# A change to a kernel

A Trainium2 kernel in raw Bass. Each change is traced through the code before it is run; then its result is given, and at the end why.

## The inputs

From the reference program:

~~~python
D_MODEL = 1024
BATCH = 1
SEQ = 256
DEPTH = 2
GRID_W = 64
CTX_LEN = 256
N_MIXERS = 4
HEAD_DIM = 64
ATTN_SCALE = HEAD_DIM ** -0.5
ROPE_THETA = 10000.0
NORM_EPS = 1e-6
Q_BLOCK = 128
N_MOD = 6
DA_HEADS = D_MODEL // (2 * HEAD_DIM)
NA_HEADS = D_MODEL // HEAD_DIM
NA_ROWS_MAX = 8
NA_COLS = 16
LRU_WIDTH = D_MODEL
LRU_BLOCK = 256
LRU_BLOCKS = LRU_WIDTH // LRU_BLOCK
LRU_CONV = 4
LRU_C = 8.0
GQA_Q_HEADS = D_MODEL // HEAD_DIM
GQA_KV_HEADS = GQA_Q_HEADS // 4
D_FF = 4 * D_MODEL
N_FOX = 6
N_DSA = 5
N_SB = 5
N_IDX_HEADS = 8
IDX_DIM = 64
TOPK_MAX = 256
N_MEM = 256
N_CA_HEADS = 4
CA_HEAD_DIM = 128
D_FF_2 = 2816
N_BRANCH = 3
HALF_STEP = 0.5
FGATE_BIAS_OFFSET = 3.0
FOX_W = N_FOX * HEAD_DIM
DSA_W = N_DSA * HEAD_DIM
SB_W = N_SB * HEAD_DIM
CA_W = N_CA_HEADS * CA_HEAD_DIM
IN_SPLITS = (3 * FOX_W, N_FOX, 3 * DSA_W, N_IDX_HEADS * IDX_DIM, IDX_DIM, N_IDX_HEADS, 3 * SB_W, N_BRANCH * D_MODEL)
_drawn_inputs = setup_inputs
def setup_inputs(seed=0):
    out = dict(first_inputs(seed))
    for name, value in second_inputs(seed + 1).items():
        if name != "x":
            out[name + "_2"] = value
    return out
def setup_inputs(seed=0):
    import zlib
    import numpy as np
    out = dict(_drawn_inputs(seed))
    spreads = {}
    factors = {'norm1_g': 6.374,
     'norm2_g': 3.005,
     'a_q_norm_g': 8.0,
     'a_k_norm_g': 8.0,
     'a_lambda_q1': 4.54,
     'a_lambda_k1': 5.833,
     'a_lambda_q2': 4.504,
     'a_lambda_k2': 5.464,
     'a_subln_g': 5.749,
     'b_q_norm_g': 8.0,
     'b_k_norm_g': 8.0,
     'b_rpb': 8.0,
     'ffn1_norm_2': 4.157,
     'mix_norm_2': 2.883,
     'b_fgate_2': 49.704,
     'ca_norm_2': 8.0,
     'mem_norm_2': 8.0,
     'ffn2_norm_2': 5.457,
     'final_norm_2': 7.895}
    for name, (base, spread) in spreads.items():
        noise = np.random.default_rng([zlib.crc32(name.encode()), seed]).standard_normal(out[name].shape)
        drawn = base * np.exp(spread * noise) if base else spread * noise
        out[name] = jnp.asarray(drawn.astype(out[name].dtype))
    for name, factor in factors.items():
        out[name] = (out[name] * factor).astype(out[name].dtype)
    return out
~~~

## The kernel

This version passes the check below. Parts that the changes do not touch are left out, as marked.

~~~python
import math
from contextlib import ExitStack
import numpy as np
import concourse.bass as bass
from concourse import mybir
F32 = mybir.dt.float32
F32R = mybir.dt.float32r
I32 = mybir.dt.int32
ALU = mybir.AluOpType
ACT = mybir.ActivationFunctionType
AXIS = mybir.AxisListType
P = 128
D = 1024
KT = D // P
S = 256
CTX = slice(0, S)
LAT = slice(S, 2 * S)
ALL = slice(0, 2 * S)
DEPTH = 2
# ... lines 20 to 51 left out
RING = 3
SPLIT = 2
# ... lines 54 to 69 left out
def constant_pack():
    parts = []
    def put(name, a):
        full = np.zeros((P, a.shape[1]), np.float32)
# ... lines 74 to 119 left out
class Pool:
    def __init__(self, banks, full, free):
        self.banks, self.full, self.free = banks, full, free
        self.n, self.emptied, self.where, self.otherwise = 0, 0, {}, set()
# ... lines 124 to 128 left out
    def take(self, key):
        assert key not in self.where, key
        t = self.where[key] = self.n
        self.n += 1
        at = self.following()
        self.order.append(at)
        self.left_out = 0
        self.last[at] = t
        return self.banks[at]
    def taken_by(self, key):
        return self.banks[self.order[self.where[key]]]
    def taken_at(self, key):
        return self.banks[self.order[self.where[key]]]
    def taken(self):
        return self.last.get(self.following(), -1) + 1
    def nth(self, key):
        return self.where[key] + 1
    def bank(self, key):
        t = self.where[key]
# ... lines 148 to 152 left out
    def emptied_otherwise(self, key):
        self.otherwise.add(self.where[key])
# ... lines 155 to 157 left out
    def more(self, sem, n=1):
        self.count[sem.name] = self.count.get(sem.name, 0) + n
        return self.count[sem.name]
# ... lines 161 to 195 left out
def modulation_step(i):
    places = (0, 1, 3, 5, 6)
    n = QK_MOD + i // 8 * 5 + (places.index(i % 8) if i % 8 in places else -99)
# ... lines 199 to 201 left out
MOD_FOLDED = {0: 1, 18: 2, 34: 3}
MOD_ADDED = {2: 1, 23: 2, 36: 3}
def modulation_group(n):
    return next((g, n - first) for g, (first, count) in enumerate(MOD_GROUPS) if first <= n < first + count)
# ... lines 206 to 212 stand in the diff
    with ctx:
        start = (nc.sbuf_base + 31) // 32 * 32
        here, where = [start], {}
        ctx.enter_context(nc.sbuf_tensor("arena", [P, ARENA // 4], F32))
        def over(name, shape, at, dt=F32):
            where[name] = at
            return nc.alloc_sbuf_tensor_at(name, shape, dt, offset=at)
        def place(name, shape, dt=F32):
            t = over(name, shape, here[0], dt)
            here[0] += (4 * int(np.prod(shape[1:])) + 31) // 32 * 32
            assert here[0] <= start + ARENA, name
            return t
        sems = {}
        def sem(name):
# ... lines 227 to 236 stand in the diff
        HID2 = over("HID2", [P, 2, FF2 // P, S], where["BIG"], F32R)
        HID2h, HID2l = HID2[:, 0, :, :], HID2[:, 1, :, :]
        ring = place("ring", [P, RING, SLOT])
        Wh = place("Wh", [P, SPLIT, SLOT], F32R)
        Wl = place("Wl", [P, SPLIT, SLOT], F32R)
        con = place("con", [P, CONST_W])
        cols = place("cols", [P, N_ROWS])
        MOD = place("MOD", [P, DEPTH, N_MOD * KT, 2])
        AM = place("AM", [P, 2, KT, 2])
        gq = place("gq", [P, 6])
        lamt = place("lamt", [P, 8])
        bfg = place("bfg", [P, DEPTH, N_FOX])
        RS = place("RS", [P, 2 * S])
        RM = place("RM", [P, S])
        XQ = place("XQ", [P, 2, 2 * S])
        T12 = place("T12", [P, 2, S])
        T1, T2 = T12[:, 0, :], T12[:, 1, :]
        NT = T12[:, :, :].rearrange("p a b -> p (a b)")
        Lb = place("Lb", [P, 4, 512])
        Pb = place("Pb", [P, 6, 512])
        PT = place("PT", [P, 2, 512])
        TMP = place("TMP", [P, 2, 512])
        SQ = place("SQ", [P, 2, 512])
        RQ = place("RQ", [P, 2, 512])
        mx = place("mx", [P, 2, 4])
        nm = place("nm", [P, 2, 2])
        rs = place("rs", [P, 3, 2])
        rr = place("rr", [P, 3, 2])
        scalars = where["Lb"] + 4 * 2 * 512
        lsum = over("lsum", [P, 3, 2, 4], scalars)
        osum = over("osum", [P, 3, 4], scalars + 96)
        omean = over("omean", [P, 2, 4], scalars + 160)
        oroot = over("oroot", [P, 2, 4], scalars + 192)
        otmp = over("otmp", [P, 4], scalars + 224)
        score = XQ
        nkeep = RQ[:, 1, :].rearrange("p (t k) -> p t k", k=S)
        work = RQ[:, 0, 0:S]
        top8 = place("top8", [P, 8])
        wix = place("wix", [P, 2, N_IDX])
        fg = place("fg", [P, 2, N_FOX])
        fgw = place("fgw", [P, 2, P])
        fga = place("fga", [P, 2, N_FOX])
        def squares(k):
            return Pb[:, k, :] if k < 6 else Lb[:, k - 6, :]
# ... lines 281 to 290 left out
        posi = over("posi", [P, S], where["BIG"] + 4 * 12032, I32)
# ... lines 292 to 297 left out
        bias = [BIG[:, 2048:4096], BIG[:, 12288:14336], HTf[:, 4:8, :], Oa[:, 4:8, :]]
# ... lines 299 to 318 left out
        def quarter(t, j):
            return t[:, j // 2, j % 2 * S:(j % 2 + 1) * S]
# ... lines 321 to 333 left out
        X_AT, MEM_AT = 8, 0
# ... lines 335 to 340 left out
        v_full, v_free = sem("v_full"), sem("v_free")
        A, V = Pool(pa, a_full, a_free), Pool(pv, v_full, v_free)
# ... lines 343 to 369 left out
        sum_ready = sem("sum_ready")
# ... lines 371 to 398 left out
        ch_rounded = sem("ch_rounded")
        cl_ready = sem("cl_ready")
        ix_used = sem("ix_used")
        ch_ready = sem("ch_ready")
# ... lines 403 to 408 stand in the diff
        m_ready = sem("m_ready")
        m_two = sem("m_two")
        z_log = sem("z_log")
        z_one = sem("z_one")
# ... lines 413 to 462 left out
        def ffn_weights(gu, down):
            w = gu.rearrange("(t p) (s n) -> p t s n", p=P, s=2)
# ... lines 465 to 470 left out
        def head_out(w, heads, last=slice(0, HEAD)):
            full = heads // 2
# ... lines 473 to 557 left out
        for name, key in (("norm1", "norm1_g"), ("norm2", "norm2_g"), ("bmod", "b_mod"), ("ffn1", "ffn1_norm_2"),
                          ("mix", "mix_norm_2"), ("ca", "ca_norm_2"), ("mem", "mem_norm_2"), ("ffn2", "ffn2_norm_2"),
                          ("subln", "a_subln_g")):
            put_rows(name, I[key].rearrange("l (k p) -> (l k) p", p=P))
        put_rows("final", I["final_norm_2"].rearrange("(k p) -> k p", p=P))
        for name, key in (("aq", "a_q_norm_g"), ("ak", "a_k_norm_g"), ("bq", "b_q_norm_g"), ("bk", "b_k_norm_g")):
# ... lines 564 to 572 left out
        def _(pe):
            seen = Seen()
            state = {"block": 0, "raw": 0, "split": 0, "used": 0}
            def mm(o, lhsT, rhs, start, stop, full=None):
                m = nc.tensor.matmul(o, lhsT=lhsT, rhs=rhs, start=start, stop=stop)
                if full is not None:
                    m.then_inc(full, 1)
            def turn(o, x, full=None):
                m = nc.tensor.transpose(o, x, C("ident"))
                if full is not None:
                    m.then_inc(full, 1)
# ... lines 584 to 603 left out
            def group3(pool, key, o, pairs, ready=False):
                if pool.taken():
                    pe.wait_ge(pool.free, pool.taken())
                bank = pool.take(key)
                for i, (a, b) in enumerate(pairs):
                    if ready:
                        pe.wait_ge(lo_ready, seen.more(lo_ready))
                    m = passes(o(bank), a, b, i == 0, i == len(pairs) - 1)
                m.then_inc(pool.full, 1)
            def group(pool, key, o, pairs):
                if pool.taken():
                    pe.wait_ge(pool.free, pool.taken())
# ... lines 616 to 623 left out
            def hx(k):
                return quarter(HTh, X_AT + k), quarter(HTl, X_AT + k)
            def quarters(at, rows=lambda k: slice(0, P)):
                return lambda k: (quarter(HTh, at(k))[rows(k), :], quarter(HTl, at(k))[rows(k), :])
            def linear(pool, key, n0, offsets, x, N, ready=False, rows=lambda k: slice(0, P), tile_ready=lo_ready,
# ... lines 629 to 631 left out
                def weight(k, c, m=P):
                    return wh[rows(k), k, c:c + m], wl[rows(k), k, c:c + m]
# ... lines 634 to 641 left out
            def side_by_side(keys, N, tiles, weight, x, tile_ready=lo_ready, between=lambda k: None):
                banks = []
                for pool, key in keys:
                    if pool.taken():
                        pe.wait_ge(pool.free, pool.taken())
                    banks.append(pool.take(key))
                for k in range(tiles):
# ... lines 649 to 651 left out
                    for j, (pool, key) in enumerate(keys):
                        m = passes(banks[j][:, 0:N], weight(k, j), x(k), k == 0, k == tiles - 1)
                        if k == tiles - 1:
                            m.then_inc(pool.full, 1)
# ... lines 656 to 659 left out
            def values_half(keys, toks, n, r, between={}):
                wh, wl = split_slot()
                for t, (pool, key) in enumerate(keys):
                    if t in between:
                        between[t]()
                    if r == 0:
                        if pool.taken():
                            pe.wait_ge(pool.free, pool.taken())
# ... lines 668 to 678 left out
                    if r:
                        m.then_inc(pool.full, 1)
# ... lines 681 to 690 left out
            def norm(key, tcols):
                N = tcols.stop - tcols.start
                if key in POOLED:
                    group(A, key, lambda b: b[:, 0:N],
                          [(C("ones")[:, 0:P], squares(0)[:, 0:N],
                            lambda: pe.wait_ge(sum_ready, seen.more(sum_ready, KT - 2))),
                           (C("ones")[:, 0:P], squares(KT - 1)[:, 0:N],
                            lambda: pe.wait_ge(sq_ready, seen.more(sq_ready, KT)))])
                else:
                    group(A, key, lambda b: b[:, 0:N],
                          [(C("ones")[:, 0:P], squares(k)[:, 0:N], lambda: pe.wait_ge(sq_ready, seen.more(sq_ready)))
# ... lines 702 to 713 left out
            def turn_rows(key, rows):
# ... lines 715 to 718 left out
                m.then_inc(v_full, 1)
# ... lines 720 to 876 left out
            def first_layer(i):
# ... lines 878 to 883 left out
                for j in range(order + 2):
                    if j < order:
# ... lines 886 to 890 left out
                        def weight(k, f):
                            return wh[:, k, f * P:(f + 1) * P], wl[:, k, f * P:(f + 1) * P]
# ... lines 893 to 920 left out
                if i == 0:
                    pe.wait_ge(q_ready, seen.more(q_ready, order))
                    todo = units("diff")
                    for pool, key in value_tiles(i, 1)[-2:]:
                        pe.wait_ge(pool.free, pool.nth(key))
# ... lines 926 to 934 left out
                    N, tc = 512, ALL
# ... lines 936 to 939 left out
                else:
                    pe.wait_ge(qn_ready, seen.more(qn_ready, order))
                    for pool, key in value_tiles(i, 1)[-2:]:
                        pe.wait_ge(pool.free, pool.nth(key))
                    near_attention(("att", i))
                    pe.wait_ge(v_free, V.nth((("att", i), "O", len(NEAR_STEPS) - 1)))
                    N, tc = S, LAT
                    src = quarters(lambda k: O_AT["near"] + k)
                for n in range(4):
                    if n == 0 and i == 0:
                        linear(V, ("o", i), 0, (0, P), src, N, True, tile_ready=None, between=head_done)
                    else:
                        linear(V, ("o", i), 2 * n, (0, P), src, N)
# ... lines 953 to 955 left out
                norm(("n2", i), tc)
                for c in range(FF1 // P // CHUNK + 1):
                    if i == DEPTH - 1 and c == MEMORY_CHUNK:
                        pe.wait_ge(mem_in, 16)
                        turn_in("m", memtok, 2)
                    if i == DEPTH - 1 and c == MEMORY_CHUNK + 1:
                        norm(("nm",), CTX)
                    if c < FF1 // P // CHUNK:
                        for j in range(0, CHUNK, 2):
                            linear(A, ("up", i), c * CHUNK + j, (0, P), ht(tc), N, c == 0 and j == 0)
                    if c:
                        pe.wait_ge(lo_ready, seen.more(lo_ready, CHUNK))
                        hid = (c - 1) % 2
                        for half in range(2):
                            linear(V, ("dn", i, c - 1), 4 * half, (0, P, 2 * P, 3 * P),
                                   lambda k: (HID1h[:, hid, k, 0:N], HID1l[:, hid, k, 0:N]), N)
            def ffn(l, which):
                tag = ("f", l, which)
                for j in range(FF2 // P):
                    wh, wl = split_slot()
                    keys = [(V, (tag, "g", j)), (V, (tag, "u", j))]
                    def weight(k, s):
                        return wh[:, k, s * P:(s + 1) * P], wl[:, k, s * P:(s + 1) * P]
                    if j == 0:
# ... lines 980 to 986 stand in the diff
                half = FF2 // P // 2
                for n in range(KT):
                    if V.taken():
                        pe.wait_ge(v_free, V.taken())
                    b = V.take(((tag, "dn"), n))
                    for r in range(2):
# ... lines 993 to 1005 left out
                        else:
                            m.then_inc(v_full, 1)
                            used(V, ((tag, "dn"), n))
            def section_pairs(tag, after):
                for j, (offsets, wide) in enumerate((((0, P), (P, P)), ((0, LAST_Q), (LAST_Q, P)), ((0, P), (P, P)))):
                    linear(A, (tag, "qk"), 2 * j, offsets, hx, S, wide=wide)
# ... lines 1012 to 1018 left out
            def mixer(l):
                pe.wait_ge(const_late, 16)
                norm(("mix", l), LAT)
# ... lines 1022 to 1025 left out
                def index(block_):
                    u = INDEXED[block_]
                    t, heads = INDEX_BANKS[u]
                    nk = P * (t + 1)
                    if A.taken():
                        pe.wait_ge(a_free, A.taken())
                    b = A.take(("ix", l, u))
                    for j, h in enumerate(heads):
                        mm(b[:, j * nk:(j + 1) * nk], IQ[sub(h), h // 2, t * P:(t + 1) * P], IK[sub(h), 0, 0:nk],
                           True, True, a_full if h == heads[-1] else None)
                def index_weights():
# ... lines 1037 to 1039 left out
                    b = V.take(("iw", l))
# ... lines 1041 to 1043 left out
                    m.then_inc(v_full, 1)
                for n in range(2):
                    linear(A, (("iq", l), "qk"), 2 * n, (0, P), hx, S, n == 0)
                turned(1)
                wh, wl = split_slot()
                group3(A, (("ik", l), 0), lambda b: b[:, 0:S], [((wh[:, k, 0:P], wl[:, k, 0:P]), hx(k)) for k in range(KT)])
# ... lines 1050 to 1197 left out
        def _(act):
            seen = Seen()
            steps = [0]
            def step(ins):
                steps[0] += 1
                ins.then_inc(act_step, 1)
                act.wait_ge(act_step, steps[0])
            qn_base = [0]
            prepared = [0]
            def prepare(parts=(0, 1)):
# ... lines 1208 to 1212 left out
                if parts[0] == 0:
                    act.wait_ge(w_ready[i % RING], loaded(i))
                    if p >= SPLIT:
                        full, value = done[splits[p - SPLIT]]
                        act.wait_ge(full, value)
# ... lines 1218 to 1221 left out
            def rounded(hi, t):
                act.wait_ge(t_ready, seen.more(t_ready))
                nc.scalar.activation(hi, t, ACT.Copy).then_inc(hi_ready, 1)
            def square(k, tcols, source):
                act.wait_ge(v_free, V.nth(source))
                nc.scalar.activation(squares(k)[:, 0:tcols.stop - tcols.start], XT[:, k, tcols], ACT.Square).then_inc(sq_ready, 1)
# ... lines 1228 to 1253 left out
            def norm(key, tcols, root, shift=None, mean=None, split=False, layer=0, rest=False):
                N = tcols.stop - tcols.start
# ... lines 1256 to 1259 left out
                else:
                    b, r = A.taken_at(key), root[:, 0:N]
                    nc.scalar.activation(r, b[:, 0:N], ACT.Ln, bias=C("eps"), scale=1.0 / D).then_inc(log_ready, 1)
# ... lines 1263 to 1279 left out
            def copy_group(g):
# ... lines 1281 to 1284 left out
                nc.scalar.activation(modtwo[:, g % 2, :], mod_sum[:, 0:256], ACT.Copy).then_inc(mod_copied, 1)
            def copy_folded(g):
# ... lines 1287 to 1291 left out
                nc.scalar.activation(modt[:, g % 2, 0:2 * n], b[:, 0:2 * n], ACT.Copy).then_inc(a_free, 1)
            def diff_attention(tag, todo, also):
                for i in range(HEAD_NORM_STEPS + 3):
# ... lines 1295 to 1324 left out
                    if h is not None:
                        act.wait_ge(a_full, A.nth((tag, "OT", h)))
                        b = A.bank((tag, "OT", h))
                        nc.scalar.activation(HTh[:, h, :], b[:, 0:512], ACT.Copy, scale=gq[:, 4:5]).then_inc(oh_ready, 1)
# ... lines 1329 to 1353 left out
            def first_layer(i):
# ... lines 1355 to 1369 left out
                for j in range(len(tiles) + 1):
                    if i and 1 <= j <= KT:
                        act.wait_ge(ct_ready, j)
                        nc.scalar.activation(HTh[:, j - 1, CTX], TMP[:, (j - 1) % 2, CTX], ACT.Copy).then_inc(ch_rounded, 1)
# ... lines 1374 to 1383 left out
                    if j >= 1:
# ... lines 1385 to 1390 left out
                        inverse_root(RQ[:, (j - 1) % 2, 0:n], XQ[:, (j - 1) % 2, 0:n], b[:, 0:n], HEAD)
# ... lines 1392 to 1402 left out
                if i == 0:
# ... lines 1404 to 1412 left out
                    N, tc = 512, ALL
                else:
                    near_attention(("att", i))
                    N, tc = S, LAT
                for n in range(4):
                    square_block(("o", i), n, 2, tc)
                norm(("n2", i), tc, RS, 3, layer=i, rest=True)
                for c in range(FF1 // P // CHUNK + 1):
                    if i == DEPTH - 1 and c == MEMORY_CHUNK + 1:
                        for k in range(KT):
                            square(k, CTX, ("m", k))
                        norm(("nm",), CTX, RM)
                    if c < FF1 // P // CHUNK:
                        if c >= 2:
                            act.wait_ge(v_full, V.nth((("dn", i, c - 2), KT - 1)))
                        for j in range(CHUNK):
                            copy((("up", i), c * CHUNK + j), XQ[:, j % 2, 0:N], lambda b: b[:, 0:N], 1.0, ACT.Relu)
                            if j % 2:
                                prepare()
                            rounded(HID1h[:, c % 2, j, 0:N], TMP[:, j % 2, 0:N])
                    if c == FF1 // P // CHUNK and i == DEPTH - 1:
# ... lines 1434 to 1440 left out
            def scaled(k):
                rounded(quarter(HTh, X_AT + k), TMP[:, k % 2, 0:S])
# ... lines 1443 to 1448 left out
                        prepare()
            def ffn(l, which):
                tag = ("f", l, which)
                for j in range(FF2 // P):
# ... lines 1453 to 1461 stand in the diff
                if l == 0 and which == 1:
                    act.wait_ge(ang_ok, seen.more(ang_ok))
                    nc.scalar.activation(C("sin"), C("sin"), ACT.Sin).then_inc(rope_ok, 1)
                    nc.scalar.activation(C("cos"), C("cos"), ACT.Sin).then_inc(rope_ok, 1)
                if which == 1 or l == DEPTH - 1:
# ... lines 1467 to 1480 left out
            def index(l, block_):
                u = INDEXED[block_]
                if u >= 2:
                    act.wait_ge(ix_used, l * 2 * N_IDX + sum(len(heads) for _, heads in INDEX_BANKS[:u - 1]))
                copy(("ix", l, u), TMP[:, u % 2, :], lambda b: b[:, 0:512], 1.0, ACT.Relu)
            def pairs_of(key, dst, scale=lambda j: 1.0, func=ACT.Copy, after=lambda j: None):
# ... lines 1487 to 1491 left out
            def section_values(key, dst):
                prepare()
                n = dst.shape[2]
                for t in range(2):
                    act.wait_ge(a_full, A.nth((key, t)))
                    b = A.bank((key, t))
                    if key[0] == "fv":
                        nc.scalar.activation(fga[:, t, :], b[:, n:n + N_FOX], ACT.Copy)
                    nc.scalar.activation(dst[:, t, :], b[:, 0:n], ACT.Copy).then_inc(a_free, 1)
# ... lines 1501 to 1504 left out
            def dsa_section(tag):
                for j, (x, t) in enumerate(pair_tiles(DQ, DK)):
                    if j == 2:
                        act.wait_ge(a_full, A.nth(((tag, "qk"), j)))
                        b = A.bank(((tag, "qk"), j))
                        nc.scalar.activation(x[0:HEAD, t, :], b[0:HEAD, 0:S], ACT.Copy, scale=SCALE)
                        nc.scalar.activation(x[HEAD:LAST_Q, t, :], b[HEAD:LAST_Q, 0:S], ACT.Copy).then_inc(a_free, 1)
# ... lines 1512 to 1515 left out
            def mixer(l):
                norm(("mix", l), LAT, RS, split=True, rest=True)
# ... lines 1518 to 1579 left out
                for n in range(KT):
# ... lines 1581 to 1583 left out
                    nc.scalar.activation(quarter(HTh, M_AT[n]), quarter(TMP, n % 4), ACT.Copy).then_inc(m_hi, 1)
# ... lines 1585 to 1616 left out
            act.wait_ge(v_full, V.nth("cond"))
# ... lines 1618 to 1634 left out
        def _(dve):
# ... lines 1636 to 1638 left out
            def step(ins):
                steps[0] += 1
                ins.then_inc(dve_step, 1)
                dve.wait_ge(dve_step, steps[0])
            def halves(tcols):
                return [x for x in ((CTX, 1), (LAT, 0)) if tcols in (x[0], ALL)]
            def copy_in(key, dst, src, lo=None):
                dve.wait_ge(v_full, V.nth(key))
# ... lines 1647 to 1665 left out
            def rest(hi, lo, t):
                dve.wait_ge(hi_ready, seen.more(hi_ready))
                v.tensor_tensor(lo, t, hi.bitcast(F32), ALU.subtract).then_inc(lo_ready, 1)
# ... lines 1669 to 1722 left out
            def root(key, r, N):
                dve.wait_ge(root_ready, seen.more(root_ready))
                if A.where[key]:
                    dve.wait_ge(a_free, A.where[key])
                x, r, t = A.taken_at(key)[:, 0:N], r[:, 0:N], NT[:, 0:N]
                step(v.scalar_tensor_tensor(t, r, -0.5 / D, r, ALU.mult, ALU.mult))
                v.scalar_tensor_tensor(t, x, D * EPS, t, ALU.add, ALU.mult).then_inc(a_free, 1)
                dve.wait_ge(a_free, A.nth(key))
                step(v.scalar_tensor_tensor(r, t, 1.5, r, ALU.add, ALU.mult))
            def normed(terms, shift):
                for k in range(KT + 1):
# ... lines 1734 to 1737 left out
                    if k:
                        j = k - 1
                        dve.wait_ge(hi_ready, seen.more(hi_ready))
                        for half, _, _ in terms:
                            t, hi = TMP[:, j % 2, half], HTh[:, j, half].bitcast(F32)
# ... lines 1743 to 1760 left out
            def residual_gated(keys, i, gate, tcols, per_block, tiles=range(KT), last=(0, 1)):
                for k in tiles:
                    dve.wait_ge(v_full, V.nth(keys(k)))
# ... lines 1764 to 1771 left out
            def residual(keys, factor, tiles=range(KT), per_block=0):
                for k in tiles:
                    dve.wait_ge(v_full, V.nth(keys(k)))
                    b = V.bank(keys(k))
                    v.scalar_tensor_tensor(XT[:, k, LAT], b[:, 0:S], factor, XT[:, k, LAT],
                                           ALU.mult, ALU.add).then_inc(v_free, 1)
# ... lines 1778 to 1782 left out
            def diff_attention(tag, todo, also):
                for i in range(HEAD_NORM_STEPS + 3):
                    if i < len(todo):
                        n = todo[i][2]
                        dve.wait_ge(v_full, V.nth((tag, "S", i, 1)))
# ... lines 1788 to 1790 left out
                    if 0 <= i - 1 < len(todo):
# ... lines 1792 to 1798 left out
                        v.scalar_tensor_tensor(p0, Pb[:, u % 3 * 2 + 1, 0:n], c, p0, ALU.mult, ALU.add).then_inc(pn_ready, 1)
# ... lines 1800 to 1805 left out
                    if 0 <= i - 3 < len(todo):
# ... lines 1807 to 1809 left out
                        v.tensor_copy(Oa[:, h, t * P:(t + 1) * P], O_BANK[:, 0:P]).then_inc(o_free, 1)
                    h = last_unit(i, 5)
                    if h is not None:
# ... lines 1813 to 1817 left out
                        v.scalar_tensor_tensor(omean[:, h % 2, :], osum[:, h % 3, :], 1.0 / P, otmp[:, :],
                                               ALU.mult, ALU.add).then_inc(om_ready, 1)
                    h = last_unit(i, 7)
                    if h is not None:
# ... lines 1822 to 1825 left out
                        v.scalar_tensor_tensor(r, otmp[:, :], 1.5, r, ALU.add, ALU.mult).then_inc(rn_ready, 1)
                    also(i)
            def attention(tag, todo, mask, scale, o_dst, also=lambda i: None):
                for i in range(len(todo) + 3):
                    if i < len(todo):
                        n = todo[i][2]
                        key = (tag, "S", i)
                        dve.wait_ge(v_full, V.nth(key))
                        b = V.bank(key)
                        v.tensor_tensor_reduce(Lb[:, i % 2 * 2, 0:n], b[:, 0:n], mask(*todo[i]), -scale, -NEG,
                                               ALU.add, ALU.min, nm[:, i % 2, 0:1]).then_inc(v_free, 1)
# ... lines 1837 to 1850 left out
            def near_attention(tag):
                for s in range(len(NEAR_STEPS) + 3):
                    if s < len(NEAR_STEPS):
# ... lines 1854 to 1856 left out
                        for m in range(2):
# ... lines 1858 to 1860 left out
                            dve.wait_ge(v_full, V.nth(key))
# ... lines 1862 to 1864 left out
                            v.tensor_tensor_reduce(Lb[:, at, LAT], b[:, LAT], bias[h // 4][:, t, h % 4, :], -1.0, first,
                                                   ALU.add, ALU.min, nm[:, s % 2, m:m + 1]).then_inc(v_free, 1)
# ... lines 1867 to 1882 left out
            def rotated(x, m, key, cos, sin, wide=()):
                step(v.tensor_tensor(T1[0:m, :], x, cos[0:m, :], ALU.mult))
                dve.wait_ge(v_full, V.nth(key))
# ... lines 1886 to 1894 left out
            def first_layer(i):
# ... lines 1896 to 1905 left out
                else:
                    dve.wait_ge(a_free, A.nth(("n1", i)))
# ... lines 1908 to 1911 left out
                for j in range(len(tiles) + 1):
                    if j < len(tiles):
                        x, c, which = tiles[j]
# ... lines 1915 to 1930 left out
                if i == 0:
# ... lines 1932 to 1941 left out
                    N, tc = 512, ALL
                else:
                    near_attention(("att", i))
                    N, tc = S, LAT
                residual_gated(lambda k: (("o", i), k), i, 2, tc, 2, last=(0,))
                norm_mod(("n2", i), tc, 1, i)
                prepare((1,))
                for c in range(FF1 // P // CHUNK + 1):
                    if i == DEPTH - 1 and c == MEMORY_CHUNK:
                        turn_in("m", 2)
                    if i == DEPTH - 1 and c == MEMORY_CHUNK + 1:
                        root(("nm",), RM, S)
                    if c < FF1 // P // CHUNK:
                        for j in range(CHUNK):
                            key = (("up", i), c * CHUNK + j)
                            t = TMP[:, j % 2, 0:N]
                            dve.wait_ge(a_free, A.nth(key))
                            v.tensor_tensor(t, XQ[:, j % 2, 0:N], XQ[:, j % 2, 0:N], ALU.mult).then_inc(t_ready, 1)
                            if j % 2:
                                prepare()
                            rest(HID1h[:, c % 2, j, 0:N], HID1l[:, c % 2, j, 0:N], t)
                    if c == FF1 // P // CHUNK and i == DEPTH - 1:
# ... lines 1964 to 1971 left out
            def scaled_rest(k):
                rest(quarter(HTh, X_AT + k), quarter(HTl, X_AT + k), TMP[:, k % 2, 0:S])
# ... lines 1974 to 1982 left out
            def ffn(l, which):
                tag = ("f", l, which)
                for j in range(FF2 // P):
                    if j == 0:
# ... lines 1987 to 1998 stand in the diff
                    if j:
                        prepare()
                    rest(HID2h[:, j, :], HID2l[:, j, :], t)
                    if l == 0 and which == 1 and j == 4:
                        angles()
                early = which == 2 and l < DEPTH - 1
                for k in range(KT):
# ... lines 2006 to 2008 left out
                    dve.wait_ge(v_full, V.nth(((tag, "dn"), k)))
                    b = V.bank(((tag, "dn"), k))
                    x = XT[:, k, LAT]
                    step(v.scalar_tensor_tensor(x, b[:, S:2 * S], 0.5, x, ALU.mult, ALU.add))
                    v.scalar_tensor_tensor(x, b[:, 0:S], 0.5, x, ALU.mult, ALU.add).then_inc(v_free, 1)
# ... lines 2014 to 2019 left out
            def search(t, part, parts):
# ... lines 2021 to 2023 left out
                if part == 0:
                    step(v.tensor_tensor(w, score[:, t, 0:n], causal, ALU.add))
# ... lines 2026 to 2031 left out
            def merge(l, br, blocks_=range(2)):
                dve.wait_ge(g_ready, 3 * l + br + 1)
                for n in [4 * c + j for c in blocks_ for j in range(4)]:
                    key = (("br", l, br), n)
                    dve.wait_ge(v_full, V.nth(key))
                    b = V.bank(key)
                    dst = (M[:, n, :], quarter(RQ, n % 4), T12[:, n % 2, :])[br]
# ... lines 2039 to 2041 left out
                    if br == 2:
# ... lines 2043 to 2046 left out
                        v.tensor_tensor(quarter(TMP, n % 4), M[:, n, :], dst, ALU.add).then_inc(t_ready, 1)
                    if n % 4 == 3:
                        prepare()
            def mixer(l):
# ... lines 2051 to 2053 left out
                def index(u):
                    t, heads = INDEX_BANKS[u]
                    nk = P * (t + 1)
                    dve.wait_ge(a_free, A.nth(("ix", l, u)))
                    s = score[:, t, 0:nk]
                    for j, h in enumerate(heads):
                        x = TMP[:, u % 2, j * nk:(j + 1) * nk]
                        if h == 0:
                            ins = v.tensor_scalar(s, x, wix[:, t, h:h + 1], None, ALU.mult)
                        else:
                            ins = v.scalar_tensor_tensor(s, x, wix[:, t, h:h + 1], s, ALU.mult, ALU.add)
                        ins.then_inc(ix_used, 1)
                        dve.wait_ge(ix_used, seen.more(ix_used))
                def index_weights():
                    dve.wait_ge(v_full, V.nth(("iw", l)))
# ... lines 2069 to 2113 left out
                def stick(step_):
# ... lines 2115 to 2124 left out
                    if h is not None:
                        dve.wait_ge(v_full, V.nth(("za", l, h)))
                        b = V.bank(("za", l, h))
                        v.tensor_tensor(ZL[:, h % 4, :], b[:, 0:512], ZL[:, h % 4, :], ALU.add).then_inc(v_free, 1)
                    h = stick_step(step_, 7)
                    if h is not None:
                        r, j = stick_place(h)
                        hi, lo = [quarter(x, j)[r, :] for x in (HTh, HTl)]
# ... lines 2133 to 2165 left out
            def angles():
# ... lines 2167 to 2173 left out
                step(v.tensor_scalar(T1, T1, magic, None, ALU.add))
                step(v.tensor_scalar(T1, T1, -magic, None, ALU.add))
# ... lines 2176 to 2178 left out
                for c in (turn1, turn2, turn3):
                    step(v.scalar_tensor_tensor(T2, T1, -c, T2, ALU.mult, ALU.add))
                lim = 3.1415925
                cos, sin = C("cos"), C("sin")
                step(v.tensor_scalar(cos, T2, pi / 2, None, ALU.add))
                step(v.tensor_scalar(T1, cos, pi, -2 * pi, ALU.is_gt, ALU.mult))
                step(v.tensor_tensor(cos, cos, T1, ALU.add))
# ... lines 2186 to 2188 left out
            for i in range(DEPTH):
                first_layer(i)
            for l in range(DEPTH):
# ... lines 2192 to 2195 left out
            root(("fin",), RS, S)
            for k in range(KT):
                v.scalar_tensor_tensor(HTf[:, k, LAT], XT[:, k, LAT], col("final", k), RS[:, 0:S],
                                       ALU.mult, ALU.mult).then_inc(h_ready, 1)
        @block.gpsimd
        def _(pool):
            def mask_columns(c, n):
                x = bias[c][:, n // 4, n % 4, :]
                nc.gpsimd.tensor_tensor(x, x, C("ncol"), ALU.add).then_inc(bias_ok, 1)
            steps = [0]
            def step(ins):
                steps[0] += 1
                ins.then_inc(pool_step, 1)
                pool.wait_ge(pool_step, steps[0])
            def context_norm():
                r, x, t = RS[:, CTX], PT[:, 1, CTX], PT[:, 0, CTX]
                g = nc.gpsimd
                pool.wait_ge(am_ready, 1)
                pool.wait_ge(a_free, A.nth(("n1", 1)))
                step(g.tensor_tensor(t, r, r, ALU.mult))
                step(g.tensor_tensor(t, t, x, ALU.mult))
                step(g.tensor_scalar(t, t, -0.5, 1.5, ALU.mult, ALU.add))
                step(g.tensor_tensor(r, r, t, ALU.mult))
                for k in range(KT + 1):
                    if k < KT:
# ... lines 2221 to 2224 left out
                        g.tensor_scalar(u, u, AM[:, 0, k, 1:2], MOD[:, 1, k, 1:2], ALU.mult, ALU.add).then_inc(ct_ready, 1)
                    if k:
                        j = k - 1
                        pool.wait_ge(ch_rounded, k)
# ... lines 2229 to 2240 stand in the diff
            nc.gpsimd.memset(fgw[:, :, :], 0.0)
            for tile, p0, n, lo, hi, src in row_loads:
                pool.dma_start(rowt[p0:p0 + n, tile, lo:hi], src).then_inc(rows_in, 16)
            for j, name in enumerate(("a_lambda_q1", "a_lambda_k1", "a_lambda_q2", "a_lambda_k2")):
                pool.dma_start(lamv[:, j, :], spread(I[name], [[1, HEAD]])).then_inc(small_in, 16)
            pool.dma_start(bfg[:, :, :], spread(I["b_fgate_2"], [[N_FOX, DEPTH], [1, N_FOX]])).then_inc(small_in, 16)
            for h in range(DA_HEADS):
                r = oroot[:, h % 2, :]
                pool.wait_ge(rn_ready, h + 1)
# ... lines 2250 to 2255 stand in the diff
            for c in range(2):
                for dst, src in bias_rows(c):
                    pool.dma_start(dst, src).then_inc(bias_in, 16)
                pool.wait_ge(bias_in, (c + 1) * 16 * 16)
# ... lines 2260 to 2267 left out
                    if part == 0:
                        pool.wait_ge(bias_late[c], 16 * 16)
                    for n in range(2 * part, 2 * part + 2):
                        mask_columns(2 + c, n)
# ... lines 2272 to 2279 stand in the diff
                        nc.gpsimd.memset(DQw[other_rows(h), h:4:2, :], 0.0)
                for h in range(2):
                    ins = nc.gpsimd.memset(FQ[other_rows(h), h:N_FOX:2, :], -1.0)
                ins.then_inc(pads_ready, 1)
# ... lines 2284 to 2288 left out
                        nc.gpsimd.tensor_tensor(z, z, C("before"), ALU.mult).then_inc(z_one, 1)
# ... lines 2290 to 2293 left out
                        nc.gpsimd.tensor_tensor(w, w, C("before"), ALU.mult).then_inc(z_att, 1)
                for n in range(KT):
                    pool.wait_ge(v_free, V.nth((("br", l, 1), n)))
                    nc.gpsimd.tensor_tensor(M[:, n, :], M[:, n, :], quarter(RQ, n % 4), ALU.add).then_inc(m_two, 1)
                for n in range(KT):
# ... lines 2299 to 2304 stand in the diff
        def _(sp):
            sp.dma_start(con[:, 0:P], I["pack"][:, 0:P]).then_inc(ident_in, 16)
            sp.dma_start(rowc[0:KT, 0, :], I["c"].rearrange("l (k p) -> (l k) p", p=P)).then_inc(cond_in, 16)
            sp.dma_start(rowc[KT:2 * KT, 0, :], I["c_ctx"].rearrange("(k p) -> k p", p=P)).then_inc(cond_in, 16)
            for i, (_, tiles, width, parts) in enumerate(blocks):
                if i >= RING:
                    if blocks[i - RING][0]:
                        sp.wait_ge(w_split, 2 * (splits.index(i - RING) + 1))
                    else:
                        full, value = done[i - RING]
                        sp.wait_ge(full, value)
# ... lines 2316 to 2349 left out
~~~

## The check

Each version is built for the chip and then run in the instruction-level simulator with its race detector on. The run must end, and the outputs must be finite and agree with the reference within bounds. A version can fail by a data race, a semaphore race, a deadlock, NaN or inf, wrong values, a read of memory that it has not written, or a refusal by the build. The simulator fills memory that was never written with NaN and refuses most reads of bytes that still belong to an earlier tile.

## Change 1, to the kernel above

~~~diff
--- before.py
+++ after.py
@@ -206,7 +206,7 @@
 HEAD_NORM_STEPS = 4 * DA_HEADS + 10
 NORMS = ([("n1", 0), ("n2", 0), ("n1", 1), ("n2", 1), ("nm",)]
          + [key for l in range(DEPTH) for key in ((("f", l, 1), "n"), ("mix", l), ("ca", l), (("f", l, 2), "n"))] + [("fin",)])
-POOLED = [(("f", l, which), "n") for l in range(DEPTH) for which in (1, 2)] + [("fin",)]
+POOLED = [key for key in NORMS if key not in (("n1", 0), ("nm",))]
 OUT_SPLITS = {30: 0, 31: 1, 33: 0, 35: 1}
 def program(nc, I, out):
     ctx = ExitStack()
@@ -227,10 +227,10 @@
             sems[name] = ctx.enter_context(nc.semaphore(name))
             return sems[name]
         XT = place("XT", [P, KT, 2 * S])
-        HTh = place("HTh", [P, KT, 2 * S], F32R)
-        HTl = place("HTl", [P, KT, 2 * S], F32R)
-        HTf = over("HTf", [P, KT, 2 * S], where["HTh"])
-        Oa = over("Oa", [P, KT, 2 * S], where["HTl"])
+        HT = place("HT", [P, 2, KT, 2 * S], F32R)
+        HTh, HTl = HT[:, 0, :, :], HT[:, 1, :, :]
+        HTf = over("HTf", [P, KT, 2 * S], where["HT"])
+        Oa = over("Oa", [P, KT, 2 * S], where["HT"] + 4 * KT * 2 * S)
         BIG = place("BIG", [P, 14336])
         HID1h = over("HID1h", [P, 2, CHUNK, 2 * S], where["BIG"], F32R)
         HID1l = over("HID1l", [P, 2, CHUNK, 2 * S], where["BIG"] + 4 * 2 * CHUNK * 2 * S, F32R)
@@ -403,6 +403,7 @@
         g_ready = sem("g_ready")
         z_dif = sem("z_dif")
         silu_ready = sem("silu_ready")
+        half_ready = sem("half_ready")
         log_ready = sem("log_ready")
         root_ready = sem("root_ready")
         m_hi = sem("m_hi")
@@ -980,7 +981,19 @@
                         side_by_side(keys, S, KT, weight, hx)
                     else:
                         for s, (pool, key) in enumerate(keys):
-                            group3(pool, key, lambda b: b[:, 0:S], [(weight(k, s), hx(k)) for k in range(KT)])
+                            if pool.taken():
+                                pe.wait_ge(pool.free, pool.taken())
+                            b = pool.take(key)
+                            for k in range(KT):
+                                hi, lo = weight(k, s)
+                                both = HT[:, :, (X_AT + k) // 2, (X_AT + k) % 2 * S:(X_AT + k) % 2 * S + S]
+                                if k:
+                                    nc.tensor.matmul(b[:, 0:S], lhsT=lo, rhs=hx(k)[0], start=False, stop=False)
+                                m = nc.tensor.matmul(b.rearrange("p (a n) -> p a n", a=2), lhsT=hi, rhs=both,
+                                                     start=k == 0, stop=k == KT - 1)
+                                if k == 0:
+                                    nc.tensor.matmul(b[:, 0:S], lhsT=lo, rhs=hx(k)[0], start=False, stop=False)
+                            m.then_inc(pool.full, 1)
                     used(V, (tag, "u", j))
                     if j == 0:
                         norm((tag, "n"), LAT)
@@ -1453,9 +1466,17 @@
                     if j == 0:
                         prepare()
                         norm((tag, "n"), LAT, RS)
+                    def half_copied(s):
+                        if j:
+                            key = (tag, "gu"[s], j)
+                            act.wait_ge(v_full, V.nth(key))
+                            nc.scalar.activation(quarter(PT, 2 * (j % 2) + s), V.taken_at(key)[:, S:2 * S],
+                                                 ACT.Copy).then_inc(half_ready, 1)
+                    half_copied(0)
                     act.wait_ge(v_free, V.nth((tag, "g", j)))
                     g = XQ[:, j % 2, 0:S]
                     nc.scalar.activation(g, g, ACT.Silu).then_inc(silu_ready, 1)
+                    half_copied(1)
                     if j:
                         prepare()
                     rounded(HID2h[:, j, :], TMP[:, j % 2, 0:S])
@@ -1987,12 +2008,21 @@
                         prepare()
                         root((tag, "n"), RS, S)
                     dve.wait_ge(v_full, V.nth((tag, "g", j)))
+                    if j:
+                        dve.wait_ge(half_ready, seen.more(half_ready))
                     b = V.bank((tag, "g", j))
-                    v.tensor_tensor(XQ[:, j % 2, 0:S], b[:, 0:S], RS[:, 0:S], ALU.mult).then_inc(v_free, 1)
+                    g = XQ[:, j % 2, 0:S]
+                    if j:
+                        step(v.tensor_tensor(g, b[:, 0:S], quarter(PT, 2 * (j % 2)), ALU.add))
+                    v.tensor_tensor(g, g if j else b[:, 0:S], RS[:, 0:S], ALU.mult).then_inc(v_free, 1)
                     dve.wait_ge(v_full, V.nth((tag, "u", j)))
+                    if j:
+                        dve.wait_ge(half_ready, seen.more(half_ready))
                     b = V.bank((tag, "u", j))
                     t = TMP[:, j % 2, 0:S]
-                    v.tensor_tensor(t, b[:, 0:S], RS[:, 0:S], ALU.mult).then_inc(v_free, 1)
+                    if j:
+                        step(v.tensor_tensor(t, b[:, 0:S], quarter(PT, 2 * (j % 2) + 1), ALU.add))
+                    v.tensor_tensor(t, t if j else b[:, 0:S], RS[:, 0:S], ALU.mult).then_inc(v_free, 1)
                     dve.wait_ge(v_free, V.nth((tag, "u", j)))
                     dve.wait_ge(silu_ready, seen.more(silu_ready))
                     v.tensor_tensor(t, t, XQ[:, j % 2, 0:S], ALU.mult).then_inc(t_ready, 1)
@@ -2229,12 +2259,12 @@
                         g.tensor_tensor(HTl[:, j, CTX], TMP[:, j % 2, CTX], HTh[:, j, CTX].bitcast(F32),
                                         ALU.subtract).then_inc(cl_ready, 1)
             added = [0]
-            def sum_squares(key):
-                at, a = NORMS.index(key) * KT, squares(0)[:, 0:S]
+            def sum_squares(key, N=S):
+                at, a = NORMS.index(key) * KT, squares(0)[:, 0:N]
                 pool.wait_ge(sq_ready, at + 1)
                 for k in range(1, KT - 1):
                     pool.wait_ge(sq_ready, at + k + 1)
-                    nc.gpsimd.tensor_tensor(a, a, squares(k)[:, 0:S], ALU.add).then_inc(sum_ready, 1)
+                    nc.gpsimd.tensor_tensor(a, a, squares(k)[:, 0:N], ALU.add).then_inc(sum_ready, 1)
                     added[0] += 1
                     pool.wait_ge(sum_ready, added[0])
             nc.gpsimd.memset(cT, 0.0).then_inc(c_zero, 1)
@@ -2250,6 +2280,8 @@
                 each = bass.AP(tensor=r.tensor, offset=r.offset, ap=[list(r.ap[0]), [1, 4], [0, P]])
                 o = Oa[:, h, :].rearrange("p (t d) -> p t d", d=P)
                 nc.gpsimd.tensor_tensor(o, o, each, ALU.mult).then_inc(on_ready, 1)
+            sum_squares(("n2", 0), 2 * S)
+            sum_squares(("n1", 1), 2 * S)
             pool.wait_ge(const_late, 16)
             pool.wait_ge(v_free, V.nth((("dn", 0, FF1 // P // CHUNK - 1), KT - 1)))
             context_norm()
@@ -2272,8 +2304,10 @@
             pool.wait_ge(v_free, V.nth((("att", 1), "O", len(NEAR_STEPS) - 1)))
             pool.dma_start(posi[:, :], spread(I["positions_2"], [[1, S]])).then_inc(pos_in, 16)
             pool.dma_start(memtok[:, :, :], I["mem_2"][0].rearrange("(t p) d -> p t d", p=P)).then_inc(mem_in, 16)
+            sum_squares(("n2", 1))
             for l in range(DEPTH):
                 sum_squares((("f", l, 1), "n"))
+                sum_squares(("mix", l))
                 pool.wait_ge(v_full, V.nth(((("f", l, 1), "dn"), KT - 1)))
                 if l == 0:
                     for h in range(2):
@@ -2299,6 +2333,7 @@
                     pool.wait_ge(m_hi, l * KT + n + 1)
                     nc.gpsimd.tensor_tensor(quarter(HTl, M_AT[n]), quarter(TMP, n % 4),
                                             quarter(HTh, M_AT[n]).bitcast(F32), ALU.subtract).then_inc(m_ready, 1)
+                sum_squares(("ca", l))
                 sum_squares((("f", l, 2), "n"))
             sum_squares(("fin",))
         @block.sync
~~~

### Trace

1. The hunks in order:
- `POOLED` grows from the FFN norms and `fin` to every norm except `("n1", 0)` and `("nm",)`.
- `HTh` and `HTl` become halves of one tile `HT`, and `HTf` and `Oa` alias it by byte offset.
- A new semaphore `half_ready` appears.
- PE, FFN `j >= 1`: each of the g and u groups becomes two matmuls per k. One has a 512-wide output (hi·hi in columns 0:256, hi·lo in 256:512), the other is lo·hi into 0:256.
- ACT copies columns 256:512 of each such bank to a quarter of `PT` and increments `half_ready`.
- DVE waits `half_ready`, adds the two halves, then multiplies by `RS`.
- Pool: `sum_squares` takes `N`; calls are added for n2/0, n1/1, n2/1, mix and ca.

2. Layout of `HT`. The tile is `[P, 2, 8, 512]` fp32, 32768 bytes per partition. The two old tiles took 16384 each, both multiples of 32, so every later address stays. `Oa` at `where["HT"] + 4 * KT * 2 * S` is +16384, the old address of `HTl`. `HTh = HT[:, 0, :, :]` is sliced as `HID2h` already is. Uses of `where["HTh"]` in omitted lines cannot be checked; the printed ones are all replaced.

3. The operand `both`. For k=0 the index is 8: row 4, columns 0:256. For k=7 it is 15: row 7, columns 256:512. That is `quarter(HTh, X_AT + k)` in plane 0 and the same quarter of `HTl` in plane 1. The moving operand has 2 x 256 = 512 columns, and the output is 512 fp32, one bank, which the Trainium skill's PSUM page gives as the limit. Partition dim 0 is untouched. At j=0 `side_by_side` goes through the tiles with `lo_ready`, so both planes are complete before j=1.

4. Do the accumulation bits come out right? At k=0 the 512-wide matmul has `start=True`: it clears the bank's bits, overwrites all 512 columns and sets their bits. Then lo·hi with `start=False` adds into 0:256. At k=1..7 lo·hi adds, then the wide one adds to both halves. The last instruction is the wide one with `stop=True`, and it carries `m.then_inc(pool.full, 1)`. The PSUM page says matmuls complete in program order, so that increment covers all sixteen. The sum of halves is hi·hi + lo·hi + hi·lo, the three-product form `hi, lo` pairs call for.

5. `b.rearrange("p (a n) -> p a n", a=2)` needs a 512-wide bank and an object with `rearrange`. Other lines read `b[:, 0:512]` from V, and `("dn")` uses `b[:, S:2 * S]`. The creation of `pv` is left out, so whether it holds handles or views is not visible; tensors are shown with `rearrange` in either case.

6. Can ACT and DVE touch one bank together? For j=1, g: ACT waits `v_full` at g's number, reads 256:512, increments `half_ready` to 1. DVE waits `v_full`, then `half_ready >= 1`, before its read of 0:256. For u: ACT's second copy makes it 2, and DVE waits 2 before reading u's bank. PE refills a bank only on `v_free`, raised by the multiplication, which follows the completed `step` add. Reads are therefore serial. Only ACT increments `half_ready`, in the order g, u. With j up to 21 the count ends at 42 per call, and `seen.more` follows it.

7. Does a cycle form? At iteration j ACT does: wait g full, copy, wait g free (DVE, needs copy 1), Silu, wait u full, copy 2, `prepare`, `rounded`. DVE does: g, then u (needs copy 2), then `silu_ready`. Copy 2 stands before the wait on `t_ready`, so DVE gets it. The new block on `v_full` of u before `prepare` needs PE to finish u_j; u_j uses the same split slot as g_j, which ACT has already waited for. A `prepare` at j therefore serves a later slot, and PE does not need it for u_j. It closes.

8. `PT` reuse. Quarter `2 * (j % 2) + s` is rewritten at j+2. For s=0, ACT at j passed `act.wait_ge(v_free, V.nth((tag, "g", j)))`, after the add that read it. For s=1, `rounded` waits `t_ready` of j, after u's add and multiplication. Both precede the rewrite. Earlier users are attention and `context_norm`; the latter finishes before `ct_ready` is consumed in layer 1, and attention results feed the residual that precedes the FFN. No printed FFN line uses `PT` otherwise. The next attention's writes follow FFN outputs that depend on those adds.

9. DVE read-after-write. The add into `g` or `t` is wrapped in `step`, which waits for its own completion before the in-place multiplication. One operand is PSUM and one SBUF in the add, and two SBUF tiles in the multiplication, all starting at partition 0. For `t`, `dve.wait_ge(v_free, V.nth((tag, "u", j)))` precedes the Silu product, as it did.

10. `POOLED` counts. PE order of pooled norms: n2/0, n1/1, n2/1, f(0,1), mix 0, ca 0, f(0,2), f(1,1), ..., fin. Pool's calls run in the same order. Each adds 6 to `sum_ready`, and PE waits `KT - 2` = 6 more each time. `sq_ready` thresholds: n2/0 at 8, n1/1 at 16, n2/1 at 24, nm occupies 32..39 unpooled, f(0,1) at 40. PE takes nm's eight one by one and the pooled ones by `seen.more(sq_ready, KT)`, so totals agree.

11. Widths. n2/0 has `tc = ALL`, N=512, and pool sums `2 * S`. n1/1 also covers context, since `context_norm` uses `RS[:, CTX]` from it; `2 * S` fits. n2/1, mix and ca are LAT, 256. `squares(6)` and `squares(7)` are `Lb[:, 0:2]`, whereas the small head scalars begin at `Lb[:, 2]`, so a 512-wide sum stays clear.

12. Does pool's in-order queue block a producer? n2/0 and n1/1 sit after the `on_ready` loop and before `context_norm`, which waits on n1/1 anyway; the bias loads behind it already waited for the last `dn` of layer 0. n2/1 sits after the `memtok` DMA has been issued, so `mem_in` is not held back. The mix sum sits before the `pads_ready` memsets; mix squares come from FFN 1's output, which needs no pads. The ca sum follows the `m_ready` loop, which feeds it.

13. Could squares be overwritten while pool sums? Pool waits `sum_ready` after each addition, and PE reads `squares(0)` only after six. ACT's norm depends on `a_full`, which follows PE, hence pool. The next writers of `Pb` and `Lb` come behind that norm. The hidden ACT branch (omitted lines before its `else`) cannot be keyed on `POOLED` as printed: nm is outside `POOLED`, yet DVE calls `root(("nm",), RM, S)` and waits `root_ready`.

14. Weighing: no fault was found on the printed lines. The riskiest access is DVE's read of a g or u bank beside ACT's copy of its other half; `dve.wait_ge(half_ready, seen.more(half_ready))` before the read closes it. Remaining doubt lies in the hidden bank type and hidden norm lines. The forecast is a pass.

Verdict before the run: it passes the check (chance of passing: 82 in 100).

### Result

The version passed the check.

## Why change 1 passed

A near version read memory that it had not written, or went out of bounds:

~~~text
RuntimeError: Attempt to read data for sbuf tensor HT_52 (id: 10) accessed memory that's potentially conflicting with
  - HTh_50 (line 219, 
~~~

From that version to this one:

~~~diff
--- before.py
+++ after.py
@@ -228,9 +228,8 @@
             return sems[name]
         XT = place("XT", [P, KT, 2 * S])
-        HTh = place("HTh", [P, KT, 2 * S], F32R)
-        HTl = place("HTl", [P, KT, 2 * S], F32R)
-        HT = over("HT", [P, 2, KT, 2 * S], where["HTh"], F32R)
-        HTf = over("HTf", [P, KT, 2 * S], where["HTh"])
-        Oa = over("Oa", [P, KT, 2 * S], where["HTl"])
+        HT = place("HT", [P, 2, KT, 2 * S], F32R)
+        HTh, HTl = HT[:, 0, :, :], HT[:, 1, :, :]
+        HTf = over("HTf", [P, KT, 2 * S], where["HT"])
+        Oa = over("Oa", [P, KT, 2 * S], where["HT"] + 4 * KT * 2 * S)
         BIG = place("BIG", [P, 14336])
         HID1h = over("HID1h", [P, 2, CHUNK, 2 * S], where["BIG"], F32R)
~~~

The easiest place to break is the wide operand `both`, which reads the hi and lo quarters in one access. In the near version `HTh` and `HTl` were two placed tiles and `HT` a third tensor laid over both with `over("HT", ..., where["HTh"], F32R)`. Its run stopped on a read of `HT_52` that "accessed memory that's potentially conflicting with" `HTh_50`: the bytes had been written under the name `HTh` and were read under another. The address was right; the name was not.

Here `HT = place("HT", [P, 2, KT, 2 * S], F32R)` is the tensor and `HTh, HTl = HT[:, 0, :, :], HT[:, 1, :, :]` are views of it, so `rounded`, `rest` and the matmul all go through one tensor. The rule, that most reads through an alias of bytes last written under another tensor are refused, comes from the message and the check. `HTf` and `Oa` remain aliases, but they are written and read under their own names in the printed lines.

The other risk, ACT and DVE reading one bank, is closed by `dve.wait_ge(half_ready, seen.more(half_ready))`, since the PSUM page counts two engines' reads of one bank and quadrant at once as a collision.

On a chip. No chip run of this version is shown, and a pass in the simulator leaves that open.

The trace in hindsight. The trace reached a pass, and step 2 met the `HT` hunk, but only as address arithmetic: sizes and offsets are right, yet it never asked under which name the bytes of `both` are written, the point the near version failed on. Step 3 says both planes are "complete" without the name either. Step 14 ranks the bank access as riskiest; the near version's run shows the naming risk as real.

False as worded: step 8's claim that `context_norm` "finishes before `ct_ready` is consumed". Only its printed uses of `PT` end before the `ct_ready` increments; its loop runs on and waits `pool.wait_ge(ch_rounded, k)`, which ACT raises after consuming `ct_ready`. The conclusion on `PT` stands, though step 8's list of earlier users rests on left-out lines. Steps 2, 5 and 13 also rest on left-out lines. The counts 42, 8, 16, 24, 40 and 6 recompute. The result settles the `rearrange` doubt and the hidden norm lines.

To carry over. When one operand is made to span two buffers, check that the last write of each of those bytes before the new read goes through the same tensor as that read, by views and not by a second tensor laid over the address.
